# Rework of the norms between the first FFN and the mixer, and of the final norm and stores: accumulation split over VectorE and GpSimd, separate PSUM broadcast banks, earlier mixer fills

A Trainium2 kernel in raw Bass, reviewed for correctness before it was run.

## The reference

~~~python
import math
import jax, jax.numpy as jnp
from jax import lax
import numpy as np
D_MODEL = 1024
BATCH = 1
SEQ = 1024
DEPTH = 1
CTX_LEN = 256
GRID_W = 64
CHUNK = 128
RET_HEADS = 4
RET_QK_DIM = 128
RET_V_DIM = 128
RET_WIDTH = RET_HEADS * RET_V_DIM
GMLP_GROUPS = 4
GMLP_GROUP_DIM = 128
GMLP_WIDTH = GMLP_GROUPS * GMLP_GROUP_DIM
MIX_WIDTH = RET_WIDTH + GMLP_WIDTH
IN_COLS = 4 * RET_WIDTH + 2 * GMLP_WIDTH
D_FF = 2816
N_MOD = 9
ROPE_BASE = 10000.0
EPS = 1e-6
kernel_name = "hybrid_retention_gmlp_macaron_dit"
def rmsnorm(x, g):
    xf = x.astype(jnp.float32)
    y = xf * lax.rsqrt(jnp.mean(xf * xf, axis=-1, keepdims=True) + EPS)
    return (y * g.astype(jnp.float32)).astype(x.dtype)
def modulate(h, shift, scale):
    return h * (1 + scale) + shift
def swiglu(h, w1, w2):
    gate, up = jnp.split(h @ w1, 2, axis=-1)
    return (jax.nn.silu(gate) * up) @ w2
def to_heads(t, n_heads):
    b, n, _ = t.shape
    return t.reshape(b, n, n_heads, -1).transpose(0, 2, 1, 3)
def rope_2d(t, row, col):
    half = t.shape[-1] // 2
    n_freq = half // 2
    freqs = ROPE_BASE ** (-jnp.arange(n_freq, dtype=jnp.float32) / n_freq)
    ang = jnp.concatenate([row[:, None] * freqs, col[:, None] * freqs], axis=-1)
    cos, sin = jnp.cos(ang), jnp.sin(ang)
    t1, t2 = t[..., :half], t[..., half:]
    return jnp.concatenate([t1 * cos - t2 * sin, t1 * sin + t2 * cos], axis=-1)
def retention_scan(q, k, v, log_gamma, s0):
    b, h, n, dk = q.shape
    dv = v.shape[-1]
    nc = n // CHUNK
    idx = jnp.arange(CHUNK, dtype=jnp.float32)
    diff = idx[:, None] - idx[None, :]
    lower = diff >= 0
    dmask = jnp.where(lower[None], jnp.exp(jnp.where(lower, diff, 0.0)[None] * log_gamma[:, None, None]), 0.0)
    xi = jnp.exp((idx + 1.0)[None] * log_gamma[:, None])
    zeta = jnp.exp((CHUNK - 1.0 - idx)[None] * log_gamma[:, None])
    chunk_decay = jnp.exp(CHUNK * log_gamma)
    def to_chunks(t):
        return t.reshape(b, h, nc, CHUNK, -1).transpose(2, 0, 1, 3, 4)
    def step(s, qkv):
        qc, kc, vc = qkv
        scores = jnp.einsum('bhid,bhjd->bhij', qc, kc) * dmask
        o = (jnp.einsum('bhij,bhjv->bhiv', scores, vc)
             + jnp.einsum('bhid,bhdv->bhiv', qc * xi[:, :, None], s))
        s_new = chunk_decay[:, None, None] * s + jnp.einsum('bhjd,bhjv->bhdv', kc * zeta[:, :, None], vc)
        return s_new, o
    s_fin, o = lax.scan(step, s0, (to_chunks(q), to_chunks(k), to_chunks(v)))
    o = o.transpose(1, 2, 0, 3, 4).reshape(b, h, n, dv)
    return o, s_fin
def bidir_retention(q, k, v, lg_fwd, lg_bwd, s0_fwd, s0_bwd):
    flip = lambda t: t[:, :, ::-1]
    o_f, s_f = retention_scan(q, k, v, lg_fwd, s0_fwd)
    o_b, s_b = retention_scan(flip(q), flip(k), flip(v), lg_bwd, s0_bwd)
    return o_f + flip(o_b), s_f, s_b
def retention_readout(y, gate):
    y = y * lax.rsqrt(jnp.mean(y * y, axis=-1, keepdims=True) + EPS)
    b, h, n, dv = y.shape
    y = y.transpose(0, 2, 1, 3).reshape(b, n, h * dv).astype(gate.dtype)
    return y * jax.nn.silu(gate)
def chunk_gmlp(u, v, w_s, b_s):
    b, n, _ = u.shape
    nc = n // CHUNK
    vg = v.reshape(b, nc, CHUNK, GMLP_GROUPS, GMLP_GROUP_DIM).astype(jnp.float32)
    mu = jnp.mean(vg, axis=-1, keepdims=True)
    var = jnp.mean(jnp.square(vg - mu), axis=-1, keepdims=True)
    vn = ((vg - mu) * lax.rsqrt(var + EPS)).astype(u.dtype)
    mixed = jnp.einsum('gpq,bcqgd->bcpgd', w_s, vn) + b_s.T[None, None, :, :, None]
    ug = u.reshape(b, nc, CHUNK, GMLP_GROUPS, GMLP_GROUP_DIM)
    return (ug * mixed).reshape(b, n, GMLP_WIDTH)
def split_proj(p):
    r, g = RET_WIDTH, GMLP_WIDTH
    return jnp.split(p, [r, 2 * r, 3 * r, 4 * r, 4 * r + g], axis=-1)
def setup_inputs(seed: int = 0) -> dict:
    key = jax.random.key(seed)
    ks = jax.random.split(key, 20)
    f32 = jnp.float32
    nrm = lambda k, s, sc: jax.random.normal(k, s, f32) * sc
    base_rate = np.log(-np.log(1.0 - 2.0 ** (-5.0 - np.arange(RET_HEADS)))).astype(np.float32)
    ret_decay = jnp.asarray(base_rate)[None, None, :] + nrm(ks[12], (DEPTH, 2, RET_HEADS), 0.05)
    return {
        "x": nrm(ks[0], (BATCH, SEQ, D_MODEL), 1.0),
        "c": nrm(ks[1], (BATCH, D_MODEL), 1.0),
        "ctx": nrm(ks[2], (BATCH, CTX_LEN, D_MODEL), 1.0),
        "c_ctx": nrm(ks[3], (D_MODEL,), 1.0),
        "w_ada": nrm(ks[4], (DEPTH, D_MODEL, N_MOD * D_MODEL), 0.02),
        "b_ada": nrm(ks[5], (DEPTH, N_MOD * D_MODEL), 0.02),
        "norm_g": 1.0 + nrm(ks[6], (DEPTH, 3, D_MODEL), 0.02),
        "ffn1_w1": nrm(ks[7], (DEPTH, D_MODEL, 2 * D_FF), D_MODEL ** -0.5),
        "ffn1_w2": nrm(ks[8], (DEPTH, D_FF, D_MODEL), D_FF ** -0.5),
        "w_in": nrm(ks[9], (DEPTH, D_MODEL, IN_COLS), D_MODEL ** -0.5),
        "ret_decay": ret_decay,
        "gmlp_ws": nrm(ks[10], (DEPTH, GMLP_GROUPS, CHUNK, CHUNK), 0.5 * CHUNK ** -0.5),
        "gmlp_bs": 1.0 + nrm(ks[11], (DEPTH, GMLP_GROUPS, CHUNK), 0.02),
        "w_out": nrm(ks[13], (DEPTH, MIX_WIDTH, D_MODEL), MIX_WIDTH ** -0.5),
        "ffn2_w1": nrm(ks[14], (DEPTH, D_MODEL, 2 * D_FF), D_MODEL ** -0.5),
        "ffn2_w2": nrm(ks[15], (DEPTH, D_FF, D_MODEL), D_FF ** -0.5),
        "final_g": 1.0 + nrm(ks[16], (D_MODEL,), 0.02),
    }
def reference(x, c, ctx, c_ctx, w_ada, b_ada, norm_g, ffn1_w1, ffn1_w2, w_in, ret_decay,
              gmlp_ws, gmlp_bs, w_out, ffn2_w1, ffn2_w2, final_g):
    b, n, _ = x.shape
    rows = n // GRID_W
    row = jnp.repeat(jnp.arange(rows, dtype=jnp.float32), GRID_W)
    col = jnp.tile(jnp.arange(GRID_W, dtype=jnp.float32), rows)
    k_scale = RET_QK_DIM ** -0.5
    for l in range(DEPTH):
        last = l == DEPTH - 1
        m_x = [t[:, None, :] for t in jnp.split(jax.nn.silu(c) @ w_ada[l] + b_ada[l], N_MOD, axis=-1)]
        m_c = [t[None, None, :] for t in jnp.split(jax.nn.silu(c_ctx) @ w_ada[l] + b_ada[l], N_MOD, axis=-1)]
        x = x + 0.5 * m_x[2] * swiglu(modulate(rmsnorm(x, norm_g[l, 0]), m_x[0], m_x[1]), ffn1_w1[l], ffn1_w2[l])
        ctx = ctx + 0.5 * m_c[2] * swiglu(modulate(rmsnorm(ctx, norm_g[l, 0]), m_c[0], m_c[1]), ffn1_w1[l], ffn1_w2[l])
        px = modulate(rmsnorm(x, norm_g[l, 1]), m_x[3], m_x[4]) @ w_in[l]
        pc = modulate(rmsnorm(ctx, norm_g[l, 1]), m_c[3], m_c[4]) @ w_in[l]
        qx, kx, vx, gx, ux, vgx = split_proj(px)
        qc, kc, vc, gc, uc, vgc = split_proj(pc)
        lg_fwd = -jnp.exp(ret_decay[l, 0].astype(jnp.float32))
        lg_bwd = -jnp.exp(ret_decay[l, 1].astype(jnp.float32))
        qch = to_heads(qc, RET_HEADS).astype(jnp.float32)
        kch = to_heads(kc, RET_HEADS).astype(jnp.float32) * k_scale
        vch = to_heads(vc, RET_HEADS).astype(jnp.float32)
        s_zero = jnp.zeros((b, RET_HEADS, RET_QK_DIM, RET_V_DIM), jnp.float32)
        yc, s_fwd_c, s_bwd_c = bidir_retention(qch, kch, vch, lg_fwd, lg_bwd, s_zero, s_zero)
        qxh = rope_2d(to_heads(qx, RET_HEADS).astype(jnp.float32), row, col)
        kxh = rope_2d(to_heads(kx, RET_HEADS).astype(jnp.float32), row, col) * k_scale
        vxh = to_heads(vx, RET_HEADS).astype(jnp.float32)
        yx, _, _ = bidir_retention(qxh, kxh, vxh, lg_fwd, lg_bwd, s_fwd_c, s_bwd_c)
        ret_x = retention_readout(yx, gx)
        gm_x = chunk_gmlp(jax.nn.gelu(ux), jax.nn.gelu(vgx), gmlp_ws[l], gmlp_bs[l])
        x = x + m_x[5] * (jnp.concatenate([ret_x, gm_x], axis=-1) @ w_out[l])
        if not last:
            ret_c = retention_readout(yc, gc)
            gm_c = chunk_gmlp(jax.nn.gelu(uc), jax.nn.gelu(vgc), gmlp_ws[l], gmlp_bs[l])
            ctx = ctx + m_c[5] * (jnp.concatenate([ret_c, gm_c], axis=-1) @ w_out[l])
        x = x + 0.5 * m_x[8] * swiglu(modulate(rmsnorm(x, norm_g[l, 2]), m_x[6], m_x[7]), ffn2_w1[l], ffn2_w2[l])
        if not last:
            ctx = ctx + 0.5 * m_c[8] * swiglu(modulate(rmsnorm(ctx, norm_g[l, 2]), m_c[6], m_c[7]), ffn2_w1[l], ffn2_w2[l])
    return rmsnorm(x, final_g)
_drawn_inputs = setup_inputs
def setup_inputs(seed=0):
    import zlib
    import numpy as np
    out = dict(_drawn_inputs(seed))
    spreads = {}
    factors = {}
    for name, (base, spread) in spreads.items():
        noise = np.random.default_rng([zlib.crc32(name.encode()), seed]).standard_normal(out[name].shape)
        drawn = base * np.exp(spread * noise) if base else spread * noise
        out[name] = __import__('jax').numpy.asarray(drawn.astype(out[name].dtype))
    for name, factor in factors.items():
        out[name] = (out[name] * factor).astype(out[name].dtype)
    return out
~~~

## The kernel before

This version passed the check below.

Parts that the change does not touch are left out, as marked.

~~~python
from contextlib import ExitStack
import numpy as np
import concourse.bass as bass
from concourse import mybir
ALU = mybir.AluOpType
ACT = mybir.ActivationFunctionType
F32 = mybir.dt.float32
F32R = mybir.dt.float32r
P = 128
D = 1024
KT = D // P
SEQ, CTX = 1024, 256
FF = 2816
NF = FF // P
HEADS, GROUPS = 4, 4
CHUNK = 128
NCH = SEQ // CHUNK
NMOD = 9
TB = 512
EPS = 1e-6
K_SCALE = float(P) ** -0.5
GRID_W = 64
UC = 256
N_ADA = NMOD * D // UC
ADA_FIRST = 14
NIT = NF // 2
U_FFN1 = 0
U_MIX = U_FFN1 + 4 * NIT
WIN = {"q": 0, "k": 2, "v": 4, "g": 6, "u": 8, "vg": 10}
MIX_UNITS = ([("ctx", "ck", 0), ("ctx", "ck", 1), ("ctx", "cv", 0), ("ctx", "cv", 1)]
             + [("lat", a, p) for p in range(2) for a in ("k", "q", "v")]
             + [("lat", a, p) for a in ("g", "vg", "u") for p in range(2)]
             + [("out", tb, p) for tb in range(2) for p in range(4)])
U_FFN2 = U_MIX + len(MIX_UNITS)
C_ABS, C_LOW, C_UP, C_XIF, C_XIB, C_END = 0, 128, 256, 384, 512, 640
Z_LAT, Z_CTX, Z_CHUNK, Z_END = (0, 1), ((2, 3), (4, 5)), 6, 8
BLOCKS = [(1, 0, CTX), (0, 0, TB), (0, TB, TB)]
NRING = 6
def mixer_fills():
    fills, late = [], []
    for i, (kind, a, p) in enumerate(MIX_UNITS):
        if kind == "ctx":
            fills.append((i, a, p, 0))
        elif kind == "out":
# ... lines 45 to 51 left out
                head = lambda h, *names: [(i, name, h, j) for name in names for j in range(2)]
                fills += head(h, "kt", "score", "uf", "ub", "o") + head(h + 1, "kt", "score")
                fills += [(i, "ysum", h, 0)] + head(h + 1, "uf", "ub") + head(h, "yscale") + head(h + 1, "o")
                late = [[(i + 1, "ysum", h + 1, 0)], [(i + 1, "yscale", h + 1, j) for j in range(2)]]
        else:
            for n in range(4):
                t, tb = (n % 2, n // 2) if (a, p) == ("u", 1) else (n // 2, n % 2)
                fills.append((i, a, 2 * p + t, tb))
                if a == "u":
                    fills.append((i, "mixed", 2 * p + t, tb))
                if late:
                    fills += late.pop(0)
    return fills
FILLS = mixer_fills()
FILL = {(name, a, b): n for n, (_, name, a, b) in enumerate(FILLS)}
LAST_FILL = [max(n for n, f in enumerate(FILLS) if f[0] == i and f[1] in (a, kind)) for i, (kind, a, _) in enumerate(MIX_UNITS)]
FIRST_FILL = [min(n for n, f in enumerate(FILLS) if f[0] == i) for i in range(len(MIX_UNITS))]
def layer(nc, x, ctx, c2, ada_units, w_units, w2_units, b_ada, norm_g, final_g, decay, ws, bs, cosine, sine, consts, powers, ident, sel, out):
    stack = ExitStack()
    with stack:
# ... lines 72 to 79 left out
        X = keep("X", [P, KT, SEQ], F32)
        HH = keep("HH", [P, KT, SEQ], F32R)
        HL = keep("HL", [P, KT, SEQ], F32R)
        WR = keep("WR", [P, 2, KT, UC], F32)
        WH = keep("WH", [P, 2, KT, UC], F32R)
        WL = keep("WL", [P, 2, KT, UC], F32R)
        MODS = keep("MODS", [P, NMOD * KT, 2], F32)
        BA = keep("BA", [P, NMOD * KT, 2], F32)
        GAIN = keep("GAIN", [P, 3, KT, 2], F32)
        GATE = keep("GATE", [P, 3, KT, 2], F32)
        NG = keep("NG", [P, 3, KT], F32)
        FG = keep("FG", [P, KT], F32)
        ID = keep("ID", [P, P], F32)
        ONES = keep("ONES", [P, P], F32)
        SEL = keep("SEL", [4, 2], F32)
        MS = keep("MS", [P, 32], F32)
        RS = keep("RS", [P, 32], F32)
        NEGH = keep("NEGH", [P, 32], F32)
        LG = keep("LG", [P, 8], F32)
        IDX = keep("IDX", [P, Z_END], F32)
        Z = keep("Z", [P, 8, Z_END], F32)
        R = top[0]
        XC = at("XC", [P, KT, CTX], F32, R)
        HCH = at("HCH", [P, KT, CTX], F32R, R + 8192)
        HCL = at("HCL", [P, KT, CTX], F32R, R + 16384)
        NTOK = SEQ + CTX
# ... lines 106 to 110 left out
        SG = at("SG", [P, 2, TB], F32, R + 65536)
        PR = at("PR", [P, 2, TB], F32, R + 69632)
        A4 = at("A4", [4, 2, UC], F32, R + 73728)
        CV = at("CV", [P, 160], F32R, R + 75776)
        CIN = at("CIN", [P, KT, 2], F32, R + 76416)
        CS = at("CS", [P, KT, 2], F32, R + 76480)
        WS = at("WS", [P, 3, KT, UC], F32, R + 45056)
# ... lines 118 to 121 left out
        NB = [norm_buffers(0, 24576, 34816, 36864, (29696, 31744, 39936, 41984)),
# ... lines 123 to 125 left out
        KF = at("KF", [P, 2, SEQ], F32, R)
        QF = at("QF", [P, 2, SEQ], F32, R + 8192)
        V = at("V", [P, NCH, UC], F32, R + 16384)
        KZ = [at(f"KZ{d}", [P, NCH, P], F32, R + 24576 + 4096 * d) for d in range(2)]
        PM = at("PM", [P, NCH, P], F32, R + 32768)
        XI = at("XI", [P, 8, P], F32, R + 36864)
        RET = at("RET", [P, HEADS, SEQ], F32, R + 40960)
        KC = at("KC", [P, 2, 2, HEADS, P], F32, R + 40960)
        VC = at("VC", [P, 2, HEADS * P], F32, R + 49152)
        CST = at("CST", [P, C_END], F32, R + 53248)
        DT = at("DT", [P, 2, P], F32, R + 55872)
        COS = at("COS", [P, SEQ], F32, R + 57344)
        SIN = at("SIN", [P, SEQ], F32, R + 61440)
        V2 = at("V2", [P, NCH, UC], F32, R + 57344)
        DG2 = at("DG2", [P, 4, P], F32, R + 67584)
        DM = at("DM", [P, HEADS, P], F32, R + 65536)
        TMP = at("TMP", [P, 2, TB], F32, R + 69632)
        S0 = at("S0", [P, 2, HEADS, P], F32, R + 73728)
        GM = at("GM", [P, GROUPS, SEQ], F32, R)
        MIXD = at("MIXD", [P, 2, TB], F32, R + 24576)
        GU = at("GU", [P, 2, TB], F32, R + 28672)
        WST = at("WST", [P, GROUPS, P], F32, R + 32768)
        BB = at("BB", [P, GROUPS, P], F32, R + 34816)
        BST = at("BST", [P, 16, 6], F32, R + 67584)
        MV = at("MV", [P, 16, 2], F32, R + 67584 + 384)
# ... lines 151 to 155 left out
        OUT = [at(f"OUT{b}", [P, KT, TB], F32, o) for b, o in enumerate((R, R + 40960))]
        PS = [stack.enter_context(nc.psum_tensor(f"PS{b}", [P, 512], F32)) for b in range(8)]
        ST_BANK, RB_BANK = PS[6], PS[7]
        sem = lambda name: stack.enter_context(nc.semaphore(name))
# ... lines 160 to 225 left out
            if name == "ysum":
                return s_ym, a + 1
            if name == "mixed":
                return s_mx, sum(f[1] == "mixed" for f in FILLS[:n + 1])
            return s_free[n % NRING], sum(FILLS[m][1] not in ("uf", "ub", "ysum", "mixed")
                                          for m in range(n % NRING, n + 1, NRING))
        def last_release(bank):
            return release(max(n for n in range(len(FILLS)) if n % NRING == bank))
        NORMS = [(0, b) for b in range(3)] + [(1, b) for b in range(3)] + [(2, 1), (2, 2), (3, 1), (3, 2)]
        J = {key: j for j, key in enumerate(NORMS)}
        FFN = [dict(T=3, blocks=BLOCKS, step=0, y=0, v=0, unit=U_FFN1, per=4),
               dict(T=2, blocks=BLOCKS[1:], step=6 * NIT, y=24 * NIT, v=2 * NIT, unit=U_FFN2, per=2)]
        y_all = [24 * NIT + 2, 40 * NIT + 2]
# ... lines 239 to 243 left out
        def down_bank(s, d):
            return (4, 5, 0, 1)[d % 4] if s else 4 + d % 2
        def tokens(t, b):
            _, t0, n = BLOCKS[b]
            return lambda k: t[:, k, t0:t0 + n]
        def streams(b):
            return (XC, HCH, HCL) if b == 0 else (X, HH, HL)
        block = stack.enter_context(nc.Block())
        @block.sync
        def _(sp):
            sp.dma_start(CIN[:, :, :], c2).then_inc(s_c, 16)
            def unit(u, slot):
                sp.dma_start(WR[:, slot], w_units[u]).then_inc(s_raw[slot], 16)
            def first_ada(a):
                if a >= 3:
                    sp.wait_ge(s_ada, a - 2)
                sp.dma_start(WS[:, a % 3], ada_units[a]).then_inc(s_first[a % 3], 16)
            def tokens_in(b):
                _, t0, n = BLOCKS[b]
# ... lines 263 to 266 left out
            for dst, src in ((LG[:, :], decay), (IDX[:, :], powers), (BA[:, :, :], b_ada),
                             (NG[:, :, :], norm_g), (FG[:, :], final_g), (ID[:, :], ident), (SEL[:, :], sel)):
                sp.dma_start(dst, src).then_inc(s_const, 16)
            tokens_in(0)
            for a in range(1, ADA_FIRST):
# ... lines 272 to 276 left out
            def ffn(f, it, w2r, prefetch):
                for j in range(2):
                    sp.wait_ge(s_w2lo, f["v"] + 2 * it + j + 1)
                    sp.dma_start(w2r[:, :], w2_units[f["v"] + 2 * it + j]).then_inc(s_w2raw, 16)
                for j in range(f["per"] if prefetch else 0):
                    u = f["unit"] + f["per"] * it + 2 + j
                    sp.wait_ge(s_lo[j % 2], (f["unit"] + j - j % 2) // 2 + (f["per"] // 2) * it + 1)
                    unit(u, j % 2)
            sp.wait_ge(s_ada, ADA_FIRST)
            with sp.Fori(0, NIT) as it:
                ffn(FFN[0], it, W2R1, True)
            sp.wait_ge(s_yd, y_all[0])
            sp.dma_start(CST[:, :], consts).then_inc(s_cst, 16)
            sp.dma_start(COS[:, :], cosine).then_inc(s_rope, 16)
            sp.dma_start(SIN[:, :], sine).then_inc(s_rope, 16)
            for u in range(U_MIX + 2, U_FFN2 + 2):
                sp.wait_ge(s_lo[u % 2], u // 2)
                unit(u, u % 2)
                if u - U_MIX == 12:
                    sp.wait_ge(s_fill, FILL["yscale", HEADS - 1, 1] + 1)
                    sp.dma_start(WST[:, :, :], ws).then_inc(s_gw, 16)
                    sp.dma_start(BB[:, :, :], bs).then_inc(s_gw, 16)
            for e in range(2):
                sp.wait_ge(s_catl[e], 8)
            with sp.Fori(0, NIT - 1) as it:
                ffn(FFN[1], it, W2R2, True)
            ffn(FFN[1], NIT - 1, W2R2, False)
            for b in range(2):
                for k in range(0, KT, 2):
                    sp.wait_ge(s_hf, 8 * J[3, b + 1] + k + 2)
                    sp.dma_start(out.rearrange("(k p) t -> p k t", p=P)[:, k:k + 2, b * TB:(b + 1) * TB],
                                 OUT[b][:, k:k + 2, :]).then_inc(s_out, 16)
            sp.wait_ge(s_out, 16 * KT)
        @block.gpsimd
        def _(pool):
            pool.memset(NEGH[:, :], -0.5).then_inc(s_w2lo, 1)
            def low(u):
                unit_low(u % 2, u + 1)
            def unit_low(slot, count):
                pool.wait_ge(s_hi, count)
                pool.tensor_tensor(WL[:, slot], WR[:, slot], WH[:, slot].bitcast(F32),
                                   ALU.subtract).then_inc(s_lo[slot], 1)
            def power(dst, src, ready, count, done):
                pool.wait_ge(ready, count)
                n = src.shape[-1]
                pool.tensor_tensor(dst, src, NEGH[:, 0:n], ALU.pow).then_inc(done, 1)
            def norm_rsqrt(place, b):
                j, n = J[place, b], BLOCKS[b][2]
                power(RS[:, 0:n // P], MS[:, 0:n // P], s_ms, j + 1, s_rs)
            def norm_low(place, b):
                n, (_, hh, hl), hf = BLOCKS[b][2], streams(b), NB[place][3]
                j = J[place, b]
                for k in range(KT):
                    pool.wait_ge(s_hh, 8 * j + k + 1)
                    pool.tensor_tensor(tokens(hl, b)(k), hf[k % 4][:, 0:n], tokens(hh, b)(k).bitcast(F32),
                                       ALU.subtract).then_inc(s_hl, 1)
            pool.wait_ge(s_w2lo, 1)
            norm_rsqrt(0, 0)
            norm_rsqrt(0, 1)
# ... lines 336 to 340 left out
            norm_low(0, 2)
            def ffn(f, it, w2r, w2h, w2l, prefetch, last=False):
                for j in range(2):
                    pool.wait_ge(s_w2hi, f["v"] + 2 * it + j + 1)
                    pool.tensor_tensor(w2l[:, j], w2r[:, :], w2h[:, j].bitcast(F32),
                                       ALU.subtract).then_inc(s_w2lo, 1)
                for j in range(f["per"] if prefetch else 0):
                    unit_low(j % 2, f["unit"] + f["per"] * it + 3 + j)
            with pool.Fori(0, NIT) as it:
                ffn(FFN[0], it, W2R1, W2H1, W2L1, True)
            norm_rsqrt(1, 0)
            norm_low(1, 0)
            norm_rsqrt(1, 1)
            low(U_MIX + 2)
            low(U_MIX + 3)
            norm_low(1, 1)
            norm_rsqrt(1, 2)
            low(U_MIX + 4)
            norm_low(1, 2)
            def decay_queries(h, d):
                hh = h % 2
                q = QF[:, hh, :].rearrange("p (c t) -> p c t", c=NCH)
                if d == 0:
                    pool.wait_ge(s_rope_done, 8 * (h // 2 + 1))
                    pool.wait_ge(s_fill, FILL["state0", 1, 0] + 1)
                    dst = RET[:, h, :].rearrange("p (c t) -> p c t", c=NCH)
                else:
                    pool.wait_ge(s_fill, FILL["score", h, 1] + 1)
                    pool.wait_ge(s_q, 2 * h + 1)
                    dst = q
                pool.tensor_tensor(dst, q, XI[:, 4 * d + h, :].unsqueeze(1).to_broadcast([P, NCH, P]),
                                   ALU.mult).then_inc(s_q, 1)
            def cat_low(n):
                k, t0 = n % 8, n // 8 * TB
                pool.wait_ge(s_cath, n + 1)
                src = RET[:, k, t0:t0 + TB] if k < 4 else GM[:, k - 4, t0:t0 + TB]
                pool.tensor_tensor(HL[:, k, t0:t0 + TB], src, HH[:, k, t0:t0 + TB].bitcast(F32),
                                   ALU.subtract).then_inc(s_catl[0], 1)
            pool.wait_ge(s_exp, 17)
            for n, (i, name, a, b) in enumerate(FILLS):
                if n == FIRST_FILL[i] and i >= 4:
# ... lines 382 to 411 left out
        def _(act):
            def high(slot, raw_count):
                act.wait_ge(s_raw[slot], raw_count)
                act.activation(WH[:, slot], WR[:, slot], ACT.Copy).then_inc(s_hi, 1)
            def mix_high(i):
                if i >= 2:
# ... lines 418 to 420 left out
            def square(place, b, k):
                n, (xs, _, _) = BLOCKS[b][2], streams(b)
                j = J[place, b]
                if 8 * j + k >= 2:
                    act.wait_ge(s_acc, 8 * j + k - 1)
                act.activation(NB[place][0][:, k % 2, 0:n], tokens(xs, b)(k), ACT.Square).then_inc(s_sq, 1)
            def norm_high(place, b):
                n, (_, hh, _) = BLOCKS[b][2], streams(b)
                j = J[place, b]
                for k in range(KT):
                    act.wait_ge(s_hf, 8 * j + k + 1)
                    act.activation(tokens(hh, b)(k), NB[place][3][k % 4][:, 0:n], ACT.Copy).then_inc(s_hh, 1)
            act.wait_ge(s_c, 16)
            act.activation(CS[:, :, :], CIN[:, :, :], ACT.Silu).then_inc(s_cv, 1)
            act.wait_ge(s_set, 1)
            act.wait_ge(s_cv, 1)
# ... lines 437 to 454 left out
            def ffn(f, it, ph, w2r, w2h, prefetch, opening=False):
                nsteps = 2 * f["T"]
                order = steps(f, opening)
                for i, (ft, t) in enumerate(order):
                    n = f["step"] + nsteps * it + i
                    nt = f["blocks"][t][2]
                    act.wait_ge(s_gu, n + 1)
                    act.activation(SG[:, i % 2, 0:nt], PS[2 * (i % 2)][:, 0:nt], ACT.Silu).then_inc(s_silu, 1)
                    act.wait_ge(s_prod, n + 3)
                    act.activation(ph[:, ft, off(f, t):off(f, t) + nt], PR[:, i % 2, 0:nt],
                                   ACT.Copy).then_inc(s_ph, 1)
                    if opening and i == 0:
                        norm_high(2, 2)
                    if i < 2:
                        if i == 0:
                            act.wait_ge(s_yd, f["y"] + 8 * f["T"] * it + 2)
                        act.wait_ge(s_w2raw, 16 * (f["v"] + i + 1) + 32 * it)
                        act.activation(w2h[:, i], w2r[:, :], ACT.Copy).then_inc(s_w2hi, 1)
# ... lines 473 to 476 left out
            def ffn1_next(it, j):
                act.wait_ge(s_ada, ADA_FIRST + 2 * it + j + 1)
                high(j, 8 * (U_FFN1 + 4) + 16 + 32 * it)
            def down_squares(f, place, t):
                for k in range(KT):
                    act.wait_ge(s_yd, f["y"] + 8 * f["T"] * (NIT - 1) + 8 * t + k + 3)
                    square(place, t + 3 - f["T"], k)
            with act.Fori(0, NIT - 1) as it:
                ffn(FFN[0], it, PH1, W2R1, W2H1, True)
                ffn1_next(it, 0)
                ffn1_next(it, 1)
            ffn(FFN[0], NIT - 1, PH1, W2R1, W2H1, True)
            ffn1_next(NIT - 1, 0)
            down_squares(FFN[0], 1, 0)
            ffn1_next(NIT - 1, 1)
            norm_high(1, 0)
            down_squares(FFN[0], 1, 1)
            mix_high(2)
            down_squares(FFN[0], 1, 2)
            mix_high(3)
            norm_high(1, 1)
            mix_high(4)
            norm_high(1, 2)
            act.wait_ge(s_cst, 16)
            for dh in range(8):
                c0 = C_XIF if dh < 4 else C_XIB
                act.activation(XI[:, dh, :], CST[:, c0:c0 + P], ACT.Exp, scale=LG[:, dh:dh + 1]).then_inc(s_exp, 1)
# ... lines 504 to 510 left out
            for n, (i, name, a, b) in enumerate(FILLS):
# ... lines 512 to 530 left out
                elif name == "o":
                    act.activation(RET[:, a, b * TB:(b + 1) * TB], ps[:, :], ACT.Copy).then_inc(s_oc, 1)
                    act.activation(KF[:, a % 2, b * TB:(b + 1) * TB], ps[:, :], ACT.Square).then_inc(free, 1)
                elif name in ("g", "u"):
# ... lines 535 to 562 left out
        def _(dve):
# ... lines 564 to 574 left out
            dve.tensor_tensor(CV[:, 0:4 * KT].rearrange("p (k c) -> p k c", c=4)[:, :, 2:4], CS[:, :, :],
                              CV[:, 0:4 * KT].rearrange("p (k c) -> p k c", c=4)[:, :, 0:2].bitcast(F32),
                              ALU.subtract).then_inc(s_cv, 1)
            def add_square(place, b, k):
                n, j = BLOCKS[b][2], J[place, b]
                sq, acc = NB[place][0], NB[place][1]
                dve.wait_ge(s_sq, 8 * j + k + 1)
                if k == 0:
                    if j:
                        dve.wait_ge(s_st, j)
                    ins = dve.tensor_copy(acc[:, 0:n], sq[:, 0, 0:n])
                else:
                    dve.wait_ge(s_acc, 8 * j + k)
                    ins = dve.tensor_tensor(acc[:, 0:n], acc[:, 0:n], sq[:, k % 2, 0:n], ALU.add)
                ins.then_inc(s_acc, 1)
            def add_squares(place, b):
                for k in range(KT):
                    add_square(place, b, k)
            def norm_mean(place, b):
                nb, j = BLOCKS[b][2] // P, J[place, b]
                dve.wait_ge(s_st, j + 1)
                dve.tensor_scalar(MS[:, 0:nb], ST_BANK[:, 0:nb], 1.0 / D, EPS, ALU.mult, ALU.add).then_inc(s_ms, 1)
            def diagonal(nb, rs, dst):
                return dve.tensor_tensor(dst, ID[:, :].unsqueeze(1).to_broadcast([P, nb, P]),
                                         rs.unsqueeze(2).to_broadcast([P, nb, P]), ALU.mult)
            def norm_diagonal(place, b):
                nb, j = BLOCKS[b][2] // P, J[place, b]
                dve.wait_ge(s_rs, j + 1)
                if j:
                    dve.wait_ge(s_rb, j)
                diagonal(nb, RS[:, 0:nb], NB[place][2][:, 0:nb, :]).then_inc(s_dg, 1)
            def scaled(place, b, k):
                n, j = BLOCKS[b][2], J[place, b]
                if 8 * j + k >= 4:
                    dve.wait_ge(s_hl, 8 * j + k - 3)
                dve.tensor_tensor(NB[place][3][k % 4][:, 0:n], tokens(streams(b)[0], b)(k), RB_BANK[:, 0:n],
                                  ALU.mult).then_inc(s_xm, 1)
            def modulated(place, b, k):
                s, _, n = BLOCKS[b]
                j, hf = J[place, b], NB[place][3][k % 4]
                dve.wait_ge(s_xm, 8 * j + k + 1)
                dve.tensor_scalar(hf[:, 0:n], hf[:, 0:n], GAIN[:, place, k, s:s + 1],
                                  MODS[:, 3 * place * KT + k, s:s + 1], ALU.mult, ALU.add).then_inc(s_hf, 1)
            def norm_apply(place, b, between=lambda k: None):
                j = J[place, b]
                dve.wait_ge(s_rb, j + 1)
                for k in range(KT + 1):
                    between(k)
                    if k < KT:
                        scaled(place, b, k)
                    if k:
                        modulated(place, b, k - 1)
            def norm_out(b):
                dve.wait_ge(s_rb, J[3, b] + 1)
                for k in range(KT):
                    dve.scalar_tensor_tensor(OUT[b - 1][:, k, :], tokens(X, b)(k), FG[:, k:k + 1],
                                             RB_BANK[:, :], ALU.mult, ALU.mult).then_inc(s_hf, 1)
            def ada_rows(a, slot, bank, rows=4):
                dve.wait_ge(s_ada, a + 1)
                dve.tensor_copy(A4[0:rows, slot, :], PS[bank][0:rows, 0:UC]).then_inc(s_a4, 1)
            def ada_mods(a, bank):
                dve.wait_ge(s_col, a + 1)
                dst, b = MODS[:, bass.ts(a, 2), :], BA[:, bass.ts(a, 2), :]
                dve.tensor_tensor(dst, PS[bank][:, UC:UC + 4].rearrange("p (t s) -> p t s", t=2), b,
                                  ALU.add).then_inc(s_mods, 1)
            def gain(place):
                dve.wait_ge(s_mods, 4 * (3 * place + 2))
                c = (3 * place + 1) * KT
                dve.scalar_tensor_tensor(GAIN[:, place], MODS[:, c:c + KT, :], 1.0,
                                         NG[:, place, :].unsqueeze(2).to_broadcast([P, KT, 2]),
                                         ALU.add, ALU.mult).then_inc(s_coef, 1)
            def gate(place):
                dve.wait_ge(s_mods, 4 * (3 * place + 3))
                c = (3 * place + 2) * KT
                dve.tensor_scalar(GATE[:, place], MODS[:, c:c + KT, :], 1.0 if place == 1 else 0.5, None,
                                  ALU.mult).then_inc(s_coef, 1)
            def first_rows(*units):
                for a in units:
# ... lines 653 to 690 left out
            def ffn(f, it, ph, pl, last=False, opening=False):
# ... lines 692 to 714 left out
                for t in range(f["T"]):
# ... lines 716 to 718 left out
                    for k in range(KT):
                        dve.wait_ge(s_y, f["y"] + 8 * f["T"] * it + 8 * t + k + 1)
                        xv = xs[:, k, t0:t0 + nt]
                        dve.scalar_tensor_tensor(xv, PS[down_bank(s, k)][:, 0:nt], GATE[:, place, k, s:s + 1], xv,
                                                 ALU.mult, ALU.add).then_inc(s_yd, 1)
                        if (t, k) == (0, 0):
                            low_part(*final)
# ... lines 726 to 731 left out
                        if t == 1:
                            if k < 2:
                                add_square(at_next, b - 1, KT - 2 + k)
                            if k == 3:
                                norm_mean(at_next, b - 1)
                            if k == 5:
                                norm_diagonal(at_next, b - 1)
                            if k >= 3 and not first:
                                add_square(at_next, b, k - 3)
                        if t == 2:
                            if k == 0:
                                dve.wait_ge(s_rb, J[1, 0] + 1)
                            else:
                                modulated(1, 0, k - 1)
                            scaled(1, 0, k)
                    if first and t == 0:
                        ada_mods(a, 6)
                    if first and t == (0 if last else 1):
                        ada_rows(a + 1, 1, 7)
                    if first and t == (1 if last else 2):
                        ada_mods(a + 1, 7)
            with dve.Fori(0, NIT - 1) as it:
                ffn(FFN[0], it, PH1, PL1)
            gain(1)
            gain(2)
            dve.wait_ge(s_coef, 4)
            ffn(FFN[0], NIT - 1, PH1, PL1, last=True)
            modulated(1, 0, KT - 1)
            add_squares(1, 1)
            norm_mean(1, 1)
            norm_diagonal(1, 1)
            add_squares(1, 2)
            norm_apply(1, 1)
            norm_mean(1, 2)
            norm_diagonal(1, 2)
            norm_apply(1, 2)
            gate(1)
            gate(2)
            dve.wait_ge(s_coef, 6)
            def masks():
                for h in range(HEADS):
                    dve.wait_ge(s_exp, 17 + 2 * h + 2)
                    link(dve.tensor_tensor(DM[:, h, :], DT[:, 0, :], CST[:, C_LOW:C_LOW + P], ALU.mult))
                    link(dve.tensor_tensor(DT[:, 0, :], DT[:, 1, :], CST[:, C_UP:C_UP + P], ALU.mult))
                    dve.tensor_tensor(DM[:, h, :], DM[:, h, :], DT[:, 0, :], ALU.add).then_inc(s_dec, 1)
            def read(*key):
                dve.wait_ge(*release(FILL[key]))
            def cat_low(b):
                cols = slice(b * TB, (b + 1) * TB)
                for k in range(1, KT, 2):
                    dve.wait_ge(s_cath, 8 * b + k + 1)
                    src = RET[:, k, cols] if k < 4 else GM[:, k - 4, cols]
                    dve.tensor_tensor(HL[:, k, cols], src, HH[:, k, cols].bitcast(F32),
                                      ALU.subtract).then_inc(s_catl[1], 1)
            n_rope = n_gate = 0
            for n, (i, name, a, b) in enumerate(FILLS):
# ... lines 788 to 872 left out
                elif name == "mixed":
                    dve.wait_ge(s_gw, 32)
                    m = n_gate % 2
                    dve.tensor_tensor(MIXD[:, m, :].rearrange("p (c t) -> p c t", c=4), four,
                                      BB[:, a, :].unsqueeze(1).to_broadcast([P, 4, P]), ALU.add).then_inc(s_mx, 1)
                    dve.wait_ge(*release(n))
                    read("u", a, b)
                    dve.tensor_tensor(GM[:, a, cols], MIXD[:, m, :], GU[:, m, :], ALU.mult).then_inc(s_cat, 1)
                    n_gate += 1
                    if (a, b) == (GROUPS - 1, 0):
                        cat_low(0)
                elif name == "out":
                    xv = X[:, b, a * TB:(a + 1) * TB]
                    dve.scalar_tensor_tensor(xv, ps[:, :], GATE[:, 1, b, 0:1], xv, ALU.mult, ALU.add).then_inc(free, 1)
                    m = n - FILL["out", 0, 0] - 1
                    if m >= 0:
# ... lines 889 to 897 left out
            norm_mean(2, 2)
            norm_diagonal(2, 2)
            ffn(FFN[1], 0, PH2, PL2, opening=True)
            with dve.Fori(1, NIT - 1) as it:
                ffn(FFN[1], it, PH2, PL2)
            ffn(FFN[1], NIT - 1, PH2, PL2, last=True)
            for k in range(KT - 3, KT):
                add_square(3, 2, k)
            norm_out(1)
            norm_mean(3, 2)
            norm_diagonal(3, 2)
            norm_out(2)
        @block.tensor
        def _(pe):
            def mm3(dst, wh, wl, xh, xl, first, last):
                pe.matmul(dst, wh, xh, start=first, stop=False)
                pe.matmul(dst, wh, xl, start=False, stop=False)
                return pe.matmul(dst, wl, xh, start=False, stop=last)
            def norm_sum(place, b):
                j, n, acc = J[place, b], BLOCKS[b][2], NB[place][1]
                pe.wait_ge(s_acc, 8 * (j + 1))
                if j:
                    pe.wait_ge(s_ms, j)
                for c in range(n // P):
                    ins = pe.matmul(ST_BANK[:, c:c + 1], acc[:, c * P:(c + 1) * P], ONES[:, 0:1], start=True, stop=True)
                ins.then_inc(s_st, 1)
            def norm_scale(place, b):
                j, n = J[place, b], BLOCKS[b][2]
                pe.wait_ge(s_dg, j + 1)
                if j:
                    pe.wait_ge(s_hf, 8 * j)
                pe.matmul(RB_BANK[:, 0:n], ONES[:, :], NB[place][2][:, 0:n // P, :], start=True, stop=True).then_inc(s_rb, 1)
            def ada_product(a, slot, bank, count):
                pe.wait_ge(s_lo[slot], count)
                for k in range(KT):
                    for w in (WH, WL):
                        ins = pe.matmul(PS[bank][:, 0:UC], CV[:, 4 * k:4 * k + P], w[:, slot, k, :],
                                        start=(k == 0 and w is WH), stop=(k == KT - 1 and w is WL))
                ins.then_inc(s_ada, 1)
            def ada_columns(a, slot, bank, rows=4):
                pe.wait_ge(s_a4, a + 1)
                add = SEL[:, :] if rows == 4 else ID[0:2, 0:2]
# ... lines 940 to 985 left out
            def ffn(f, it, ph, pl, w2h, w2l, last=False, opening=False):
# ... lines 987 to 1020 left out
                for t in range(T):
                    s, t0, nt = f["blocks"][t]
                    b = t + 3 - T
                    o = SEQ if s else t0
                    pe.wait_ge(s_pl, f["step"] + 2 * T * it + order.index((1, t)) + 3)
                    pe.wait_ge(s_w2lo, f["v"] + 2 * it + 3)
                    for d in range(KT):
                        base = f["y"] + 8 * T * it + 8 * t
                        if s and d in (2, 3):
                            pe.wait_ge(s_prod, f["step"] + 2 * T * it + 2 * T + 1)
                        else:
                            pe.wait_ge(s_yd, base + d + (-1 if s and d >= 4 else 1))
                        for ft in range(2):
                            cols = slice(d * P, (d + 1) * P)
                            ins = mm3(PS[down_bank(s, d)][:, 0:nt], w2h[:, ft, cols], w2l[:, ft, cols],
                                      ph[:, ft, o:o + nt], pl[:, ft, o:o + nt], ft == 0, ft == 1)
                        ins.then_inc(s_y, 1)
                        if last and (t, d) == (1, 2):
                            norm_sum(1 if first else 3, b - 1)
                        if last and (t, d) == (1, 6):
                            norm_scale(1 if first else 3, b - 1)
                    if first and t == 0:
                        ada_columns(a, 0, 6)
                    if first and t == (0 if last else 1):
                        ada_product(a + 1, 1, 7, f["unit"] // 2 + 2 * it + 2)
                    if first and t == (1 if last else 2):
                        ada_columns(a + 1, 1, 7)
            with pe.Fori(0, NIT - 1) as it:
                ffn(FFN[0], it, PH1, PL1, W2H1, W2L1)
            ffn(FFN[0], NIT - 1, PH1, PL1, W2H1, W2L1, last=True)
            pe.wait_ge(s_prod, 6 * NIT + 2)
            pe.wait_ge(s_yd, y_all[0])
            for n, (i, name, a, b) in enumerate(FILLS):
                ps = PS[n % NRING]
                slot = i % 2
                wh, wl = WH[:, slot], WL[:, slot]
                if n == FIRST_FILL[i]:
                    pe.wait_ge(s_lo[slot], (U_MIX + i) // 2 + 1)
                if n >= NRING:
                    pe.wait_ge(*release(n - NRING))
                cols = slice(b * TB, (b + 1) * TB)
                hh = a % 2
                if name in ("ck", "cv"):
                    pe.wait_ge(s_hl, 8 * (J[1, 0] + 1))
                    for tb in range(2):
                        for k in range(KT):
                            t = slice(tb * P, (tb + 1) * P)
                            ins = mm3(ps[:, tb * UC:(tb + 1) * UC], HCH[:, k, t], HCL[:, k, t],
                                      wh[:, k, :], wl[:, k, :], k == 0, k == KT - 1)
                elif name == "state0":
                    for key in (("ck", 0, 0), ("ck", 1, 0), ("cv", 0, 0), ("cv", 1, 0)):
                        pe.wait_ge(*release(FILL[key]))
                    for h in range(HEADS):
                        for tb in range(2):
# ... lines 1075 to 1142 left out
                    for k in range(KT):
                        pe.wait_ge(s_catl[k % 2], 4 * a + k // 2 + 1)
                        w = slice(b % 2 * P, (b % 2 + 1) * P)
                        ins = mm3(ps[:, :], wh[:, k, w], wl[:, k, w], HH[:, k, a * TB:(a + 1) * TB],
                                  HL[:, k, a * TB:(a + 1) * TB], k == 0, k == KT - 1)
                ins.then_inc(s_fill, 1)
                if i < 4 and n == FIRST_FILL[i]:
                    (norm_scale if i % 2 else norm_sum)(1, 1 + i // 2)
                if (name, a, b) == ("out", 1, 0):
                    norm_sum(2, 1)
                if (name, a, b) == ("out", 1, 2):
                    norm_scale(2, 1)
            ffn(FFN[1], 0, PH2, PL2, W2H2, W2L2, opening=True)
            with pe.Fori(1, NIT - 1) as it:
# ... lines 1157 to 1187 left out
def kernel(x, c, ctx, c_ctx, w_ada, b_ada, norm_g, ffn1_w1, ffn1_w2, w_in, ret_decay,
# ... lines 1189 to 1218 left out
    args = [nc.dram_tensor(k, v.shape, mybir.dt.from_np(v.dtype), kind="ExternalInput").ap()
            for k, v in arrays.items()]
    out = nc.dram_tensor("out", (D, SEQ), F32, kind="ExternalOutput").ap()
# ... lines 1222 to 1225 left out
~~~

## The change

The change shortens two serial stretches, the one between the first FFN and the mixer and the one at the final norm. Squares of the first latent block are summed during the down projection, five by VectorE and three by GpSimd, and its mean and diagonal are computed before the FFN ends. The scale broadcasts (1,0), (1,2) and (3,2) get banks of their own, so they need not wait for readers of `RB_BANK`. Two weight low parts move to VectorE, the first key fills go by token block, and the output stores taper to smaller pieces at the end.

~~~diff
--- before.py
+++ after.py
@@ -34,8 +34,9 @@
 U_FFN2 = U_MIX + len(MIX_UNITS)
 C_ABS, C_LOW, C_UP, C_XIF, C_XIB, C_END = 0, 128, 256, 384, 512, 640
 Z_LAT, Z_CTX, Z_CHUNK, Z_END = (0, 1), ((2, 3), (4, 5)), 6, 8
 BLOCKS = [(1, 0, CTX), (0, 0, TB), (0, TB, TB)]
+DVE_SQUARES = 5
 NRING = 6
 def mixer_fills():
     fills, late = [], []
     for i, (kind, a, p) in enumerate(MIX_UNITS):
@@ -54,9 +55,9 @@
                 fills += [(i, "ysum", h, 0)] + head(h + 1, "uf", "ub") + head(h, "yscale") + head(h + 1, "o")
                 late = [[(i + 1, "ysum", h + 1, 0)], [(i + 1, "yscale", h + 1, j) for j in range(2)]]
         else:
             for n in range(4):
-                t, tb = (n % 2, n // 2) if (a, p) == ("u", 1) else (n // 2, n % 2)
+                t, tb = (n % 2, n // 2) if (a, p) in (("k", 0), ("u", 1)) else (n // 2, n % 2)
                 fills.append((i, a, 2 * p + t, tb))
                 if a == "u":
                     fills.append((i, "mixed", 2 * p + t, tb))
                 if late:
@@ -228,8 +229,10 @@
             if name == "mixed":
                 return s_mx, sum(f[1] == "mixed" for f in FILLS[:n + 1])
             return s_free[n % NRING], sum(FILLS[m][1] not in ("uf", "ub", "ysum", "mixed")
                                           for m in range(n % NRING, n + 1, NRING))
+        def scale_bank(place, b):
+            return {(1, 0): PS[2], (1, 2): ST_BANK, (3, 2): PS[0]}.get((place, b), RB_BANK)
         def last_release(bank):
             return release(max(n for n in range(len(FILLS)) if n % NRING == bank))
         NORMS = [(0, b) for b in range(3)] + [(1, b) for b in range(3)] + [(2, 1), (2, 2), (3, 1), (3, 2)]
         J = {key: j for j, key in enumerate(NORMS)}
@@ -300,14 +303,14 @@
                 sp.wait_ge(s_catl[e], 8)
             with sp.Fori(0, NIT - 1) as it:
                 ffn(FFN[1], it, W2R2, True)
             ffn(FFN[1], NIT - 1, W2R2, False)
-            for b in range(2):
-                for k in range(0, KT, 2):
-                    sp.wait_ge(s_hf, 8 * J[3, b + 1] + k + 2)
-                    sp.dma_start(out.rearrange("(k p) t -> p k t", p=P)[:, k:k + 2, b * TB:(b + 1) * TB],
-                                 OUT[b][:, k:k + 2, :]).then_inc(s_out, 16)
-            sp.wait_ge(s_out, 16 * KT)
+            stores = [(0, 0, 4), (0, 4, 8), (1, 0, 2), (1, 2, 4), (1, 4, 6), (1, 6, 7), (1, 7, 8)]
+            for b, k, end in stores:
+                sp.wait_ge(s_hf, 8 * J[3, b + 1] + end)
+                sp.dma_start(out.rearrange("(k p) t -> p k t", p=P)[:, k:end, b * TB:(b + 1) * TB],
+                             OUT[b][:, k:end, :]).then_inc(s_out, 16)
+            sp.wait_ge(s_out, 16 * len(stores))
         @block.gpsimd
         def _(pool):
             pool.memset(NEGH[:, :], -0.5).then_inc(s_w2lo, 1)
             def low(u):
@@ -322,12 +325,12 @@
                 pool.tensor_tensor(dst, src, NEGH[:, 0:n], ALU.pow).then_inc(done, 1)
             def norm_rsqrt(place, b):
                 j, n = J[place, b], BLOCKS[b][2]
                 power(RS[:, 0:n // P], MS[:, 0:n // P], s_ms, j + 1, s_rs)
-            def norm_low(place, b):
+            def norm_low(place, b, first=0, last=KT):
                 n, (_, hh, hl), hf = BLOCKS[b][2], streams(b), NB[place][3]
                 j = J[place, b]
-                for k in range(KT):
+                for k in range(first, last):
                     pool.wait_ge(s_hh, 8 * j + k + 1)
                     pool.tensor_tensor(tokens(hl, b)(k), hf[k % 4][:, 0:n], tokens(hh, b)(k).bitcast(F32),
                                        ALU.subtract).then_inc(s_hl, 1)
             pool.wait_ge(s_w2lo, 1)
@@ -348,15 +351,19 @@
                     unit_low(j % 2, f["unit"] + f["per"] * it + 3 + j)
             with pool.Fori(0, NIT) as it:
                 ffn(FFN[0], it, W2R1, W2H1, W2L1, True)
             norm_rsqrt(1, 0)
-            norm_low(1, 0)
+            for k in range(DVE_SQUARES, KT):
+                j = J[1, 1]
+                pool.wait_ge(s_sq, 8 * j + k + 1)
+                pool.wait_ge(s_acc, 8 * j + k)
+                pool.tensor_tensor(NB[1][1][:, :], NB[1][1][:, :], NB[1][0][:, k % 2, :], ALU.add).then_inc(s_acc, 1)
+            norm_low(1, 0, 0, 4)
             norm_rsqrt(1, 1)
+            norm_low(1, 0, 4)
+            norm_rsqrt(1, 2)
             low(U_MIX + 2)
-            low(U_MIX + 3)
             norm_low(1, 1)
-            norm_rsqrt(1, 2)
-            low(U_MIX + 4)
             norm_low(1, 2)
             def decay_queries(h, d):
                 hh = h % 2
                 q = QF[:, hh, :].rearrange("p (c t) -> p c t", c=NCH)
@@ -423,12 +430,12 @@
                 j = J[place, b]
                 if 8 * j + k >= 2:
                     act.wait_ge(s_acc, 8 * j + k - 1)
                 act.activation(NB[place][0][:, k % 2, 0:n], tokens(xs, b)(k), ACT.Square).then_inc(s_sq, 1)
-            def norm_high(place, b):
+            def norm_high(place, b, first=0, last=KT):
                 n, (_, hh, _) = BLOCKS[b][2], streams(b)
                 j = J[place, b]
-                for k in range(KT):
+                for k in range(first, last):
                     act.wait_ge(s_hf, 8 * j + k + 1)
                     act.activation(tokens(hh, b)(k), NB[place][3][k % 4][:, 0:n], ACT.Copy).then_inc(s_hh, 1)
             act.wait_ge(s_c, 16)
             act.activation(CS[:, :, :], CIN[:, :, :], ACT.Silu).then_inc(s_cv, 1)
@@ -488,14 +495,15 @@
             ffn(FFN[0], NIT - 1, PH1, W2R1, W2H1, True)
             ffn1_next(NIT - 1, 0)
             down_squares(FFN[0], 1, 0)
             ffn1_next(NIT - 1, 1)
+            down_squares(FFN[0], 1, 1)
             norm_high(1, 0)
-            down_squares(FFN[0], 1, 1)
+            down_squares(FFN[0], 1, 2)
             mix_high(2)
-            down_squares(FFN[0], 1, 2)
+            norm_high(1, 1, 0, 4)
             mix_high(3)
-            norm_high(1, 1)
+            norm_high(1, 1, 4)
             mix_high(4)
             norm_high(1, 2)
             act.wait_ge(s_cst, 16)
             for dh in range(8):
@@ -606,9 +614,9 @@
             def scaled(place, b, k):
                 n, j = BLOCKS[b][2], J[place, b]
                 if 8 * j + k >= 4:
                     dve.wait_ge(s_hl, 8 * j + k - 3)
-                dve.tensor_tensor(NB[place][3][k % 4][:, 0:n], tokens(streams(b)[0], b)(k), RB_BANK[:, 0:n],
+                dve.tensor_tensor(NB[place][3][k % 4][:, 0:n], tokens(streams(b)[0], b)(k), scale_bank(place, b)[:, 0:n],
                                   ALU.mult).then_inc(s_xm, 1)
             def modulated(place, b, k):
                 s, _, n = BLOCKS[b]
                 j, hf = J[place, b], NB[place][3][k % 4]
@@ -623,13 +631,13 @@
                     if k < KT:
                         scaled(place, b, k)
                     if k:
                         modulated(place, b, k - 1)
-            def norm_out(b):
+            def norm_out(b, first, last):
                 dve.wait_ge(s_rb, J[3, b] + 1)
-                for k in range(KT):
+                for k in range(first, last):
                     dve.scalar_tensor_tensor(OUT[b - 1][:, k, :], tokens(X, b)(k), FG[:, k:k + 1],
-                                             RB_BANK[:, :], ALU.mult, ALU.mult).then_inc(s_hf, 1)
+                                             scale_bank(3, b)[:, :], ALU.mult, ALU.mult).then_inc(s_hf, 1)
             def ada_rows(a, slot, bank, rows=4):
                 dve.wait_ge(s_ada, a + 1)
                 dve.tensor_copy(A4[0:rows, slot, :], PS[bank][0:rows, 0:UC]).then_inc(s_a4, 1)
             def ada_mods(a, bank):
@@ -735,16 +743,24 @@
                             if k == 3:
                                 norm_mean(at_next, b - 1)
                             if k == 5:
                                 norm_diagonal(at_next, b - 1)
+                            if first and 3 <= k < 3 + DVE_SQUARES:
+                                add_square(at_next, b, k - 3)
                             if k >= 3 and not first:
-                                add_square(at_next, b, k - 3)
+                                if k == 3:
+                                    add_square(at_next, b, 0)
+                                add_square(at_next, b, k - 2)
                         if t == 2:
                             if k == 0:
                                 dve.wait_ge(s_rb, J[1, 0] + 1)
                             else:
                                 modulated(1, 0, k - 1)
                             scaled(1, 0, k)
+                            if k == 4:
+                                norm_mean(1, 1)
+                            if k == 6:
+                                norm_diagonal(1, 1)
                     if first and t == 0:
                         ada_mods(a, 6)
                     if first and t == (0 if last else 1):
                         ada_rows(a + 1, 1, 7)
@@ -756,16 +772,22 @@
             gain(2)
             dve.wait_ge(s_coef, 4)
             ffn(FFN[0], NIT - 1, PH1, PL1, last=True)
             modulated(1, 0, KT - 1)
-            add_squares(1, 1)
-            norm_mean(1, 1)
-            norm_diagonal(1, 1)
             add_squares(1, 2)
-            norm_apply(1, 1)
-            norm_mean(1, 2)
-            norm_diagonal(1, 2)
-            norm_apply(1, 2)
+            def unit_low(u):
+                dve.wait_ge(s_hi, u + 1)
+                dve.tensor_tensor(WL[:, u % 2], WR[:, u % 2], WH[:, u % 2].bitcast(F32),
+                                  ALU.subtract).then_inc(s_lo[u % 2], 1)
+            def meanwhile(k):
+                if k == 2:
+                    norm_mean(1, 2)
+                if k == 5:
+                    norm_diagonal(1, 2)
+                if k == 6:
+                    unit_low(U_MIX + 3)
+            norm_apply(1, 1, meanwhile)
+            norm_apply(1, 2, lambda k: unit_low(U_MIX + 4) if k == 1 else None)
             gate(1)
             gate(2)
             dve.wait_ge(s_coef, 6)
             def masks():
@@ -900,14 +922,16 @@
             ffn(FFN[1], 0, PH2, PL2, opening=True)
             with dve.Fori(1, NIT - 1) as it:
                 ffn(FFN[1], it, PH2, PL2)
             ffn(FFN[1], NIT - 1, PH2, PL2, last=True)
-            for k in range(KT - 3, KT):
+            for k in range(KT - 2, KT):
                 add_square(3, 2, k)
-            norm_out(1)
+            norm_out(1, 0, 3)
             norm_mean(3, 2)
+            norm_out(1, 3, 5)
             norm_diagonal(3, 2)
-            norm_out(2)
+            norm_out(1, 5, KT)
+            norm_out(2, 0, KT)
         @block.tensor
         def _(pe):
             def mm3(dst, wh, wl, xh, xl, first, last):
                 pe.matmul(dst, wh, xh, start=first, stop=False)
@@ -922,12 +946,14 @@
                     ins = pe.matmul(ST_BANK[:, c:c + 1], acc[:, c * P:(c + 1) * P], ONES[:, 0:1], start=True, stop=True)
                 ins.then_inc(s_st, 1)
             def norm_scale(place, b):
                 j, n = J[place, b], BLOCKS[b][2]
+                bank = scale_bank(place, b)
                 pe.wait_ge(s_dg, j + 1)
-                if j:
-                    pe.wait_ge(s_hf, 8 * j)
-                pe.matmul(RB_BANK[:, 0:n], ONES[:, :], NB[place][2][:, 0:n // P, :], start=True, stop=True).then_inc(s_rb, 1)
+                earlier = [i for i, key in enumerate(NORMS[:j]) if scale_bank(*key) is bank]
+                if earlier:
+                    pe.wait_ge(s_hf, 8 * (earlier[-1] + 1))
+                pe.matmul(bank[:, 0:n], ONES[:, :], NB[place][2][:, 0:n // P, :], start=True, stop=True).then_inc(s_rb, 1)
             def ada_product(a, slot, bank, count):
                 pe.wait_ge(s_lo[slot], count)
                 for k in range(KT):
                     for w in (WH, WL):
@@ -1037,9 +1063,12 @@
                         ins.then_inc(s_y, 1)
                         if last and (t, d) == (1, 2):
                             norm_sum(1 if first else 3, b - 1)
                         if last and (t, d) == (1, 6):
+                            pe.wait_ge(s_prod, f["step"] + 2 * T * NIT + 2)
                             norm_scale(1 if first else 3, b - 1)
+                        if last and (t, d) == (2, 2):
+                            norm_sum(1, 1)
                     if first and t == 0:
                         ada_columns(a, 0, 6)
                     if first and t == (0 if last else 1):
                         ada_product(a + 1, 1, 7, f["unit"] // 2 + 2 * it + 2)
@@ -1047,18 +1076,19 @@
                         ada_columns(a + 1, 1, 7)
             with pe.Fori(0, NIT - 1) as it:
                 ffn(FFN[0], it, PH1, PL1, W2H1, W2L1)
             ffn(FFN[0], NIT - 1, PH1, PL1, W2H1, W2L1, last=True)
-            pe.wait_ge(s_prod, 6 * NIT + 2)
-            pe.wait_ge(s_yd, y_all[0])
+            norm_scale(1, 1)
             for n, (i, name, a, b) in enumerate(FILLS):
                 ps = PS[n % NRING]
                 slot = i % 2
                 wh, wl = WH[:, slot], WL[:, slot]
                 if n == FIRST_FILL[i]:
                     pe.wait_ge(s_lo[slot], (U_MIX + i) // 2 + 1)
                 if n >= NRING:
                     pe.wait_ge(*release(n - NRING))
+                elif n >= 4:
+                    pe.wait_ge(s_yd, y_all[0])
                 cols = slice(b * TB, (b + 1) * TB)
                 hh = a % 2
                 if name in ("ck", "cv"):
                     pe.wait_ge(s_hl, 8 * (J[1, 0] + 1))
@@ -1145,10 +1175,10 @@
                         w = slice(b % 2 * P, (b % 2 + 1) * P)
                         ins = mm3(ps[:, :], wh[:, k, w], wl[:, k, w], HH[:, k, a * TB:(a + 1) * TB],
                                   HL[:, k, a * TB:(a + 1) * TB], k == 0, k == KT - 1)
                 ins.then_inc(s_fill, 1)
-                if i < 4 and n == FIRST_FILL[i]:
-                    (norm_scale if i % 2 else norm_sum)(1, 1 + i // 2)
+                if n < 2:
+                    (norm_scale if n else norm_sum)(1, 2)
                 if (name, a, b) == ("out", 1, 0):
                     norm_sum(2, 1)
                 if (name, a, b) == ("out", 1, 2):
                     norm_scale(2, 1)
~~~

## The check

The check is the build for the chip, then a run in the instruction-level simulator with its race detector on. The run must end, and the outputs must be finite and agree with the reference within bounds. The ways it can end:

A. it passes
B. a data race: two accesses to the same memory (SBUF, PSUM or DRAM) that nothing orders, a PSUM bank conflict among them
C. a semaphore race: a wait that different increments can meet, or an increment or clear that is not ordered with a wait and can change what the wait sees
D. deadlock or hang: instructions wait on each other for ever, whether the build finds the cycle, the simulator stops, or the run times out
E. NaN or inf turns up in an output or on the way
F. wrong values: finite, but they differ from the reference by more than the check allows
G. a read of memory that was never written or still holds another tile's data, or an access out of bounds
H. the build refuses the kernel: no space, an operand or instruction that the hardware rules do not allow, or a check of the builder such as low-precision accumulation
I. the chip stops the program with an error

## The review, before the run

The order of risk is PSUM reuse, shared counters, deadlock, SBUF overlays, then the fill order.

**PSUM.**
- (1,0) now lands in PS[2], which the FFN up phase uses. PE first waits `s_prod >= f["step"] + 2*T*NIT + 2`. Product n gives n+3, so the last one (6·NIT−1) gives 6·NIT+2, which is exact. Down banks are 4, 5, 0 and 1, never 2.
- Fill 2 overwrites PS[2]. PE has by then passed `s_hl >= 32` at fill 0, which follows `modulated(1,0,7)` and so the last `scaled(1,0,·)`.
- Fills 0 and 1 reuse the context down banks. The (1,0) and (1,1) waits on `s_yd` cover the reads of (0,6) and (0,7). Banks 4 and 5 keep the full wait through `elif n >= 4`.
- (1,1) in PS[7] follows `s_dg >= 5`, which VectorE raises after `ada_mods(a+1, 7)`. The earlier RB readers need `s_hf >= 24`.
- (1,2) in PS[6] follows `s_dg >= 6`, after `norm_mean(1,2)` has read the bank. The next writer, `norm_sum(2,1)`, needs `s_acc >= 56`, later in VectorE order than `scaled(1,2,7)`.
- (3,2) in PS[0] is covered by the second FFN's `s_prod` wait, 10·NIT+2.

**Counters with two producers.**
- `s_acc`: VectorE reaches 37. GpSimd waits for 37 and makes 38 to 40. `norm_sum(1,1)` waits for 40, and VectorE restarts only after `s_st >= 5`. The increments are totally ordered.
- The sq buffers: `square(1,2,0)` waits `s_acc >= 39`, GpSimd's add of k=6.
- `s_lo`: units 46 (GpSimd), 48 (VectorE) and 50 (GpSimd) share slot 0. Each increment gates the next raw DMA, then the ScalarE copy, then `s_hi`. Slot 1 runs 45, 47, 49 in the same way.

**Deadlock.**
- At t=1, VectorE needs squares (1,1,0..4). ScalarE reaches them after `ffn1_next(NIT - 1, 1)`, whose `s_ada >= 36` comes from PE after t=0.
- At t=2, k=4, `norm_mean(1,1)` needs PE's sum at (2,2), hence GpSimd's adds, hence only results of t=1.
- At k=6, `norm_diagonal(1,1)` needs `norm_low(1,0,0,4)`, hence `modulated(1,0,3)`, issued at k=4.
- In `meanwhile`, k=2 needs fill 0, which needs only `norm_low(1,0)`. At k=6 `unit_low(47)` needs `modulated(1,1,3)`, fill 1 and raw unit 47, all available.
- `unit_low(48)` needs fill 2, which needs GpSimd's low of unit 46 and `norm_scale(1,2)`. Neither waits on VectorE beyond that point.

**MS, RS and the diagonal.** Each rewrite follows its reader through `s_rs`, `s_ms` or `s_rb`.

**Second FFN and final norm.** VectorE adds squares 0 and 1 at k=3, then 2 to 5, and 6 and 7 after the loop: eight in all. The `norm_out` ranges 0–3, 3–5, 5–8 cover each k once. The stores wait for 64+end and 72+end, and the last wait is 16·7 for seven DMAs. `OUT[0]` was already written before the (3,2) diagonal, so that overlap is not new.

**Fill order.** (k,0) now goes (0,0), (1,0), (0,1), (1,1). The first and last keys stay, and `FILL`, `release` and `LAST_FILL` are recomputed. Waits on whole pairs, such as `8 * (h // 2 + 1)`, are unaffected.

**Shapes and numerics.** The accumulation order is unchanged. GpSimd uses full 512-wide views for a 512-token block and touches no PSUM. VectorE already writes float32r low parts in `cat_low`.

**Least trust.** PE's fill of (k,1,0) is no longer behind block 2's `norm_low`, while `TMP` and the norm buffers are overlays whose offsets are not all shown. Full-width use of the place-1 sq, accumulator and diagonal buffers also starts earlier. The sq and accumulator buffers were already in use at t=0 of the down phase, 256 columns wide, so that part of them must lie in memory that is dead by then. A clash with the rope would need an hf buffer in the half of `TMP` that it uses, or a hidden wait that counts single key fills.

Chances: A 84%, B 6%, C 2%, D 4%, E 0.5%, F 2%, G 1%, H 0.4%, I 0.1%.
Forecast: A.

## The result

The version passed the check.

## Which parts matter

Each of these was run through the same check:

- the change without its part at lines 304 to 358 (from `for b in range(2):`) of the kernel before: deadlocked ("DeadlockException: Deadlock detected! / simulate(): machine quiescent with 38 timeline(s) still parked — deadlock: /   core 0 I-2103: parked on SemWait { wait: SyncWait { sync_type: semaphore, id: 143, ant_name: Some("down_ready"), wait_mode: sem_ge_imm, wait_value: Some(260), wait_reg: None }, receive_overhead_ns: 7 }")
- the change without its part at lines 1041 to 1150 (from `norm_scale(1 if first else 3, b - 1)`) of the kernel before: deadlocked ("DeadlockException: Deadlock detected! / simulate(): machine quiescent with 40 timeline(s) still parked — deadlock: /   core 0 I-2118: parked on SemWait { wait: SyncWait { sync_type: semaphore, id: 129, ant_name: Some("norm_sum_ready"), wait_mode: sem_ge_imm, wait_value: Some(5), wait_reg: None }, receive_overhead_ns: 7 }")

## Why

**The FFN tail.** NIT is 11. VectorE adds squares 0 to 4 of (1,1) during t=1, which takes `s_acc` from 32 to 37. GpSimd's loop `for k in range(DVE_SQUARES, KT):` takes it from 37 to 40. PE runs `norm_sum(1, 1)` between down products (2,2) and (2,3), and it waits there for 40. VectorE's `norm_mean(1, 1)` comes at k=4 of t=2.

The first left-out run removes GpSimd's half, so `s_acc` stops at 37. In code order PE comes to `norm_sum(1, 1)`, waits for 40, and has not issued (2,3). VectorE then comes to k=3 of t=2, where `s_y` must reach 240+16+3+1 = 260. The message prints 260 on "down_ready", which fits that wait. VectorE waits for PE, and PE waits for adds that nobody makes. VectorE's next adds, `add_squares(1, 2)`, come after the loop.

The second left-out run puts PE's (1,1) sum back behind fill 0, and so behind the whole FFN. VectorE comes to `norm_mean(1, 1)` after reading (2,4) and waits for `s_st` = 5, the value printed on "norm_sum_ready". `s_yd` is then 2+261 = 263, and PE's (2,7) needs 264. PE waits for VectorE, and VectorE waits for a sum that PE has later in its code. These two runs show that VectorE's part deadlocks when either the GpSimd part or the PE part is left out.

**GpSimd's order.** `scaled(1, 0, 7)` needs `s_hl` = 28, which is exactly `norm_low(1, 0, 0, 4)`. Only then does GpSimd run `norm_rsqrt(1, 1)`. With the whole `norm_low(1, 0)` in front, GpSimd would need `modulated(1,0,6)`, issued at k=7. VectorE would stand at k=6 in `norm_diagonal(1, 1)`, waiting for `s_rs` = 5. That would deadlock (not run).

**One counter, two engines.** GpSimd's add of k waits for `s_acc` = 8·4+k. VectorE restarts in `add_square(1, 2, 0)` after `s_st` = 5, which follows 40. In slot 0 of `s_lo`, unit 46 (GpSimd) comes before unit 48 (VectorE), because SP loads 48 only after `s_lo[0]` reaches 24.

**Banks.** The (1,0) broadcast enters PS[2] after `s_prod` reaches 68, the last product. Fill 2 overwrites it after fill 0 waited for `s_hl` = 32, which follows the last `scaled(1, 0, 7)`. (1,1) in PS[7] waits for `s_hf` = 24, and its diagonal follows `ada_mods(a + 1, 7)`. (1,2) in PS[6] waits for `s_dg` = 6, after `norm_mean(1, 2)` has read that bank. Fills 0 and 1 use banks whose context reads are covered by the `s_yd` waits of (1,0) and (1,1). Fills 4 and 5 use the last down banks, and `elif n >= 4` keeps a direct wait for 266. Fill 0's wait for `s_hl` = 32 also follows those reads, since VectorE issues `modulated(1, 0, KT - 1)` after them, so the printed code does not show that the direct wait is needed (not run without it).

**End of the kernel.** The stores wait for 64+`end` and 72+`end`, and the ranges of `norm_out` cover each k once. Seven DMAs meet `16 * len(stores)`.

**Not settled.** Each left-out run removes a whole group of edits, so neither tests the `s_prod` wait, `elif n >= 4`, the bank map or the fill order alone. The messages print one parked wait each; tying their names to `s_y` and `s_st` rests on value and place. The offsets in `NB`, the waits in `mix_high` and the users of the key fills are in lines left out. For those the pass with the race detector is the evidence.

## On a chip

The Trainium skill's page "PSUM — Partial Sum Buffer" says that two engines on one bank and quadrant at once raise an error and are not stalled, so the new bank uses rest on the semaphore waits in the code and on each engine's code order. No run on a chip is shown, so the speed that the change aims at is open as well.

## The review in hindsight

The forecast was right. The deciding step was the deadlock trace: "At t=2, k=4, `norm_mean(1,1)` needs PE's sum at (2,2), hence GpSimd's adds, hence only results of t=1." The two left-out runs cut this chain at its two links, and each stops with a value that the chain gives: 260 when the adds are gone, 5 when the sum stays behind fill 0.

The next bullet, that `norm_diagonal(1,1)` needs `norm_low(1,0,0,4)`, closed the other tight place, since that half needs only `modulated(1,0,3)`, issued at k=4, before VectorE waits at k=6.

The largest doubt, the overlays of the norm buffers and `TMP`, was kept as a chance because the offsets are not all printed, and the pass shows no clash. Some statements go beyond the printed code: unit 50 is given to GpSimd, and `unit_low` of 47 and 48 is said to need fills 1 and 2, while GpSimd's fill loop and the waits in `mix_high` that would show it are left out.

## What to carry to other kernels

When a wait is moved earlier in one engine's program, list every increment it needs and find each one in the code order of its own engine. Both left-out runs deadlocked because one engine's half of such a move was missing. When one counter gets increments from two engines in turn, and a wait on it could otherwise be met by different increments, count the value at each hand-over, here 37 and 40, and see that each side waits, directly or through another semaphore, for the other's last value.
